# A change to a kernel

A Trainium2 kernel in raw Bass. Each change is traced through the code before it is run; then its result is given, and at the end why.

## The inputs

From the reference program:

~~~python
D_MODEL = 2048
BATCH = 1
SEQ = 256
DEPTH = 1
FOX_HEADS = 8
FOX_HEAD_DIM = 128
FOX_BLOCK = 128
GDN_HEADS = 8
GDN_HEAD_DIM = 128
GDN_CONV = 4
GDN_CHUNK = 64
MLSTM_HEADS = 8
MLSTM_QK_DIM = 64
MLSTM_V_DIM = 128
MLSTM_CHUNK = 64
D_FF = 5632
FFN_CONV = 3
N_BRANCH = 3
EPS = 1e-6
FOX_W = FOX_HEADS * FOX_HEAD_DIM
GDN_W = GDN_HEADS * GDN_HEAD_DIM
MLSTM_QK_W = MLSTM_HEADS * MLSTM_QK_DIM
MLSTM_V_W = MLSTM_HEADS * MLSTM_V_DIM
IN_SPLITS = (
    ("fox_q", FOX_W), ("fox_k", FOX_W), ("fox_v", FOX_W), ("fox_f", FOX_HEADS),
    ("gdn_qkv", 3 * GDN_W), ("gdn_z", GDN_W), ("gdn_b", GDN_HEADS), ("gdn_a", GDN_HEADS),
    ("ml_q", MLSTM_QK_W), ("ml_k", MLSTM_QK_W), ("ml_v", MLSTM_V_W),
    ("ml_i", MLSTM_HEADS), ("ml_f", MLSTM_HEADS), ("ml_o", MLSTM_V_W),
    ("gate", N_BRANCH * D_MODEL),
)
D_IN = sum(w for _, w in IN_SPLITS)
kernel_name = "hybrid_fox_gdn_mlstm_convffn"
_drawn_inputs = setup_inputs
def setup_inputs(seed: int = 0) -> dict:
    key = jax.random.key(seed)
    ks = jax.random.split(key, 24)
    f32 = jnp.float32
    resid = (2 * DEPTH) ** -0.5
    def nrm(k, shape, scale):
        return jax.random.normal(k, shape, f32) * scale
    dt = jnp.exp(jax.random.uniform(ks[6], (DEPTH, GDN_HEADS), f32, np.log(1e-3), np.log(1e-1)))
    return {
        "x": nrm(ks[0], (BATCH, SEQ, D_MODEL), 1.0),
        "norm_mix_g": 1.0 + nrm(ks[1], (DEPTH, D_MODEL), 0.02),
        "w_in": nrm(ks[2], (DEPTH, D_MODEL, D_IN), D_MODEL ** -0.5),
        "fox_f_bias": 3.0 + nrm(ks[3], (DEPTH, FOX_HEADS), 0.5),
        "gdn_conv_w": nrm(ks[4], (DEPTH, GDN_CONV, 3 * GDN_W), GDN_CONV ** -0.5),
        "gdn_a_log": jnp.log(jax.random.uniform(ks[5], (DEPTH, GDN_HEADS), f32, 1.0, 16.0)),
        "gdn_dt_bias": dt + jnp.log(-jnp.expm1(-dt)),
        "gdn_norm_g": 1.0 + nrm(ks[7], (DEPTH, GDN_HEAD_DIM), 0.02),
        "ml_i_bias": nrm(ks[8], (DEPTH, MLSTM_HEADS), 0.1),
        "ml_f_bias": jax.random.uniform(ks[9], (DEPTH, MLSTM_HEADS), f32, 3.0, 6.0),
        "ml_norm_g": 1.0 + nrm(ks[10], (DEPTH, MLSTM_V_DIM), 0.02),
        "gate_bias": nrm(ks[11], (DEPTH, N_BRANCH * D_MODEL), 0.01),
        "w_fox_proj": nrm(ks[12], (DEPTH, FOX_W, D_MODEL), FOX_W ** -0.5),
        "w_gdn_proj": nrm(ks[13], (DEPTH, GDN_W, D_MODEL), GDN_W ** -0.5),
        "w_ml_proj": nrm(ks[14], (DEPTH, MLSTM_V_W, D_MODEL), MLSTM_V_W ** -0.5),
        "w_out": nrm(ks[15], (DEPTH, D_MODEL, D_MODEL), D_MODEL ** -0.5 * resid),
        "norm_ffn_g": 1.0 + nrm(ks[16], (DEPTH, D_MODEL), 0.02),
        "w_up": nrm(ks[17], (DEPTH, D_MODEL, 2 * D_FF), D_MODEL ** -0.5),
        "ffn_conv_w": nrm(ks[18], (DEPTH, FFN_CONV, 2 * D_FF), FFN_CONV ** -0.5),
        "w_down": nrm(ks[19], (DEPTH, D_FF, D_MODEL), D_FF ** -0.5 * resid),
        "norm_final_g": 1.0 + nrm(ks[20], (D_MODEL,), 0.02),
    }
def setup_inputs(seed=0):
    import zlib
    import numpy as np
    out = dict(_drawn_inputs(seed))
    spreads = {}
    factors = {'gdn_norm_g': 28.934,
     'ml_i_bias': 64.0,
     'ml_norm_g': 36.689,
     'gate_bias': 8.0,
     'norm_ffn_g': 5.637,
     'norm_final_g': 23.796,
     'fox_f_bias': 26.544,
     'w_fox_proj': 2.902}
    for name, (base, spread) in spreads.items():
        noise = np.random.default_rng([zlib.crc32(name.encode()), seed]).standard_normal(out[name].shape)
        drawn = base * np.exp(spread * noise) if base else spread * noise
        out[name] = __import__('jax').numpy.asarray(drawn.astype(out[name].dtype))
    for name, factor in factors.items():
        out[name] = (out[name] * factor).astype(out[name].dtype)
    return out
~~~

## The kernel

This version passes the check below. Parts that the changes do not touch are left out, as marked.

~~~python
from contextlib import ExitStack
import concourse.bass as bass
from concourse import mybir
ALU = mybir.AluOpType
ACT = mybir.ActivationFunctionType
AX = mybir.AxisListType
F32 = mybir.dt.float32
F32R = mybir.dt.float32r
P = 128
SEQ = 256
D = 2048
KT = D // P
NT = SEQ // P
# ... lines 14 to 17 left out
FF = 5632
FKT = FF // P
# ... lines 20 to 25 left out
SLOTS = 4
CHUNK = 1024
# ... lines 28 to 46 left out
N3 = N2 + 2 * KT
N4 = N3 + 8 * (FF // 256)
N5 = N4 + 2 * FKT
# ... lines 50 to 54 left out
def plan_items():
# ... lines 56 to 66 left out
    for tt in range(NT):
# ... lines 68 to 89 left out
    for kt in range(NT):
# ... lines 91 to 102 left out
    for tt in range(NT):
# ... lines 104 to 111 left out
    for tt in range(NT):
# ... lines 113 to 132 left out
    order = sorted(range(len(out)), key=lambda k: (min(out[k][0], N1 - 1), out[k][0], k))
# ... lines 134 to 136 left out
def hybrid_layer_kernel(nc, x, norm_mix_g, w_in, fox_f_bias, gdn_conv_w, gdn_a_log, gdn_dt_bias, gdn_norm_g,
# ... lines 138 to 140 left out
    with ctx:
        cursor = [nc.sbuf_base + (-nc.sbuf_base) % 2048]
        def small(name, shape, dt=F32):
            n = 4
            for s in shape[1:]:
                n *= s
            at = cursor[0]
            cursor[0] += n + (-n) % 64
            return nc.alloc_sbuf_tensor_at(name, shape, dt, offset=at)
# ... lines 150 to 153 left out
        ident = small("ident", [P, P])
# ... lines 155 to 198 left out
        fmax = small("fmax", [P, 2, 2, 4])
        fsum = small("fsum", [P, 2, 2, 4])
        ss = small("ss", [P, 4, H])
        rstd = small("rstd", [P, 4, H])
# ... lines 203 to 208 stand in the diff
        def part(name, unit, shape, dt=F32, skip=0):
            n = 4
            for s in shape[1:]:
                n *= s
# ... lines 213 to 215 left out
        x_in = part("x_in", 20, [P, NT, D])
        x_sq = part("x_sq", 14, [P, D])
        xg = part("xg", 4, [P, NT, D])
        g_row = part("g_row", 2, [1, D])
# ... lines 220 to 269 left out
        x1 = part("x1", 4, [P, NT, D])
# ... lines 271 to 274 left out
        junk = part("junk", 0, [P, D])
        xs = part("xs", 20, [P, NT, D])
        gffn = part("gffn", 16, [P, D])
        gfin = part("gfin", 24, [P, D])
        ps = ctx.enter_context(nc.psum_tensor("ps", [P, 8, 512], F32))
        def sem(name):
            return ctx.enter_context(nc.semaphore(name))
        def per_slot(name):
            return [sem(f"{name}{s}") for s in range(SLOTS)]
        raw_loaded, hi_ready, lo_ready, chunk_used = (
# ... lines 285 to 288 left out
        names = """ml_zero vs_ready rows_loaded g_loaded g_spread small_loaded x_again gffn_loaded gfin_loaded stored consts rows_turned cols_ready
            sums_ready rstd_ready xs_ready xt_written xt_hi xt_ready
# ... lines 291 to 294 left out
            egq_raw qg_ready coef_in coef_exp coef_ready vb_ready kg_ready st_ready
            mf_raw mf_ready smax_ready p_exp p_ready foxhi_ready
            me_copied me_masked mrow_ready mstat_in mstat_exp mstat_ready mtail_in mtail_exp kw_ready
            mt_raw mt_masked mt_exp mstate_ready
# ... lines 299 to 305 stand in the diff
        xt_first = [sem(f"xt_first{tt}") for tt in range(NT)]
        pair_read = [sem(f"pair_read{p}") for p in range(2)]
        up_read = [sem(f"up_read{p}") for p in range(2)]
        block = ctx.enter_context(nc.Block())
        def load(sp, c, it, dst, src):
            s = c % SLOTS
            if c >= SLOTS:
                sp.wait_ge(lo_ready[s], c // SLOTS + it)
            sp.dma_start(dst, src).then_inc(raw_loaded[s], 16)
        def split_hi(act, c, it=0):
            s, n = c % SLOTS, (640 if c == SMALL else CHUNK)
            act.wait_ge(raw_loaded[s], 16 * (c // SLOTS + 1) + (32 if s == SMALL % SLOTS and c >= SMALL else 0) + 16 * it)
            if c >= SLOTS:
                act.wait_ge(chunk_used[s], c // SLOTS + it)
            act.activation(w_hi[:, s, 0:n], raw[:, s, 0:n], ACT.Copy).then_inc(hi_ready[s], 1)
        def split_lo(eng, c, it=0):
            s, n = c % SLOTS, (640 if c == SMALL else CHUNK)
            eng.wait_ge(hi_ready[s], c // SLOTS + 1 + it)
            eng.tensor_tensor(w_lo[:, s, 0:n], raw[:, s, 0:n], w_hi[:, s, 0:n],
                              ALU.subtract).then_inc(lo_ready[s], 1)
        def on_pool(c):
            return c % SLOTS == SLOTS - 1
        def chunk_done(eng, c, it=0):
            eng.wait_ge(chunk_used[c % SLOTS], c // SLOTS + 1 + it)
        def item_written(eng, k):
            eng.wait_ge(item_done[k % 2], k // 2 + 1)
        def item_read(eng, name, *args):
            k = ITEM[name, args]
            eng.wait_ge(item_free[k % 2], k // 2 + 1)
        def units_read(eng, kind):
            for u, unit_ in enumerate(UNITS):
                if unit_[0] == kind:
                    eng.wait_ge(pair_free[u % 2], u // 2 + 1)
# ... lines 339 to 353 stand in the diff
        def first_bank(tt, half):
            return {(0, 0): 4, (1, 0): 0, (0, 1): 6, (1, 1): 4}[tt, half]
        def turned_first(tt, half):
            return (xnT[:, 8 * half:8 * half + 8, tt * P:tt * P + P], xnT[:, 8 * half:8 * half + 8, SEQ + tt * P:SEQ + tt * P + P],
                    ps[:, first_bank(tt, half):first_bank(tt, half) + 2, :].rearrange("p b (k d) -> p (b k) d", d=P))
# ... lines 359 to 376 left out
        def _(sp):
# ... lines 378 to 385 left out
            def load_first(c):
                u, t = CHUNKS[c]
                kind, col, _ = UNITS[u]
                if c == SMALL:
                    s = c % SLOTS
                    sp.wait_ge(lo_ready[s], c // SLOTS)
                    r0 = raw[:, s, 0:640].rearrange("p (t n) -> p t n", n=40)
                    for at, n, dst in ((FOX_F, 8, 0), (GDN_B, 16, 8), (ML_I, 16, 24)):
                        sp.dma_start(r0[:, :, dst:dst + n], w[:, :, at:at + n]).then_inc(raw_loaded[s], 16)
                    return
                if UNIT_CHUNKS[kind] <= 4:
                    src, n = (w_br[0] if kind == "proj" else w)[:, 4 * t:4 * t + 4, col:col + 256], 256
                else:
                    src, n = w[:, 2 * t:2 * t + 2, col:col + 512], 512
# ... lines 400 to 414 left out
            def bias(dst, src):
                sp.dma_start(dst, src.partition_broadcast(P) if src.ndim == 1 else
                             src[0, :].partition_broadcast(P)).then_inc(S["small_loaded"], 16)
# ... lines 418 to 439 left out
            sp.dma_start(x1[:, :, :], xf).then_inc(S["x_again"], 16)
            sp.dma_start(gffn[:, :], norm_ffn_g[0, :].partition_broadcast(P)).then_inc(S["gffn_loaded"], 16)
            wo = w_out.rearrange("a k n -> (a k) n")
            with sp.Fori(1, KT // 2 + 1) as i:
                for j in range(4):
                    load(sp, N2 + j, i - 1, raw[:, (N2 + j) % SLOTS, :],
                         wo[bass.ds(i * 256 + (128 * (j // 2) - 256), P), CHUNK * (j % 2):CHUNK * (j % 2) + CHUNK])
            wu = w_up.rearrange("a (t p) n -> p (a t) n", p=P)
            with sp.Fori(1, FF // 512 + 1) as i:
                for j in range(16):
                    v, side_, t = j // 8, 1 - j // 4 % 2, j % 4
                    load(sp, N3 + j, i * 4 - 4, raw[:, (N3 + j) % SLOTS, :].rearrange("p (t n) -> p t n", n=256),
                         wu[:, 4 * t:4 * t + 4, bass.ds(i * 512 + (FF * side_ + 256 * v - 512), 256)])
            sp.dma_start(gfin[:, :], norm_final_g.partition_broadcast(P)).then_inc(S["gfin_loaded"], 16)
            wd = w_down.rearrange("a k n -> (a k) n")
            with sp.Fori(1, FKT // 2 + 1) as i:
                for j in range(4):
# ... lines 457 to 471 stand in the diff
                return pe.matmul(o, l, r, start=start, stop=stop)
            def columns(c, it, xh, kt0, nkt, b0):
                s = c % SLOTS
                pe.wait_ge(hi_ready[s], c // SLOTS + 1 + it)
                for t in range(4):
                    for b in range(2):
                        at = t * 256 + b * P
                        mm(ps[:, b0 + b, :], w_hi[:, s, at:at + P], xh[:, kt0 + t, :], kt0 + t == 0, False)
                pe.wait_ge(lo_ready[s], c // SLOTS + 1 + it)
# ... lines 481 to 484 left out
                last.then_inc(chunk_used[s], 1)
            def three(o, xh, tt, s, lo, hi, start, stop):
                mm(o, xh[:, tt * P:tt * P + P], w_hi[:, s, lo:hi], start, False)
                mm(o, xh[:, tt * P:tt * P + P], w_lo[:, s, lo:hi], False, False)
                return mm(o, xh[:, SEQ + tt * P:SEQ + tt * P + P], w_hi[:, s, lo:hi], False, stop)
# ... lines 490 to 494 left out
            def tokens(c, kt0, b0):
# ... lines 496 to 500 left out
                pe.wait_ge(lo_ready[s], c // SLOTS + 1)
# ... lines 502 to 504 left out
                last.then_inc(chunk_used[s], 1)
            def row_chunk(c, it, x, first, tiles=(0, 1), free=None):
                s, half = c % SLOTS, (c - N2) % 2
                pe.wait_ge(hi_ready[s], c // SLOTS + 1 + it)
                for tt in tiles:
                    if tt == tiles[1] and free is not None:
                        pe.wait_ge(*free)
                    for q in range(2):
                        high_two(ps[:, 4 * tt + 2 * half + q, :], x, tt, s, 512 * q, 512 * q + 512, first)
                pe.wait_ge(lo_ready[s], c // SLOTS + 1 + it)
                for tt in tiles:
                    for q in range(2):
# ... lines 517 to 537 stand in the diff
                return last
            def item(k):
                _, name, args = ITEMS[k]
                if k >= 2:
                    pe.wait_ge(item_free[k % 2], k // 2)
# ... lines 543 to 554 left out
                elif name == "turn":
                    g, = args
                    pe.wait_ge(S["silu_ready"], g + 1)
                    for b in range(2):
                        for tt in range(NT):
                            if g < 4:
                                src = query(tt)[:, 2 * g + b, :]
                            elif g < 8:
                                src = gk[:, 2 * (g - 4) + b, tt * P:tt * P + P]
                            else:
                                src = vT[:, b, tt * P:tt * P + P]
# ... lines 566 to 632 left out
                elif name == "fbc":
                    kt, = args
# ... lines 635 to 716 left out
                elif name in ("gout", "mout"):
                    half, = args
                    pe.wait_ge(S["gy_ready" if name == "gout" else "my_ready"], 2)
                    src = gvt if name == "gout" else mv
# ... lines 721 to 734 left out
            def turn_first(n):
                tt, half = FIRST[n]
                pe.wait_ge(S["xs_ready"], (1, 3, 3, 4)[n])
                if n == 3:
                    pe.wait_ge(xt_first[0], 1)
                for t in range(8):
                    kt = 8 * half + t
                    last = pe.transpose(ps[:, first_bank(tt, half) + t // 4, (t % 4) * P:(t % 4) * P + P],
                                        xg[:, tt, kt * P:kt * P + P], ident[:, :])
                last.then_inc(S["xt_written"], 1)
# ... lines 745 to 747 left out
            for c, (u, t) in enumerate(CHUNKS):
# ... lines 749 to 751 left out
                if kind == "small":
                    s, b0 = c % SLOTS, 2 * (u % 2)
                    pe.wait_ge(lo_ready[s], c // SLOTS + 1)
# ... lines 755 to 757 left out
                    last.then_inc(chunk_used[s], 1)
# ... lines 759 to 799 left out
            for j in range(2 * KT - 4):
                if j in (0, 4, 12, 20):
                    pe.wait_ge(S["side_ready"], (j + 4) // 8 + 1)
                if j < 4:
                    row_chunk(N2 + j, 0, side[:, j // 2, :], j < 2, (1, 0),
                              (pair_read[1], 2 * (GROUPS // 2) + 1) if j == 0 else None)
# ... lines 806 to 829 stand in the diff
                row_chunk(N4 + j, 0, side[:, j // 2, :], j < 2, (0, 1), (up_read[1], FF // 512 + 1) if j == 0 else None)
            def ring_round(i, n):
                for j in range(n):
                    if j % 4 == 0:
                        pe.wait_ge(S["side_ready"], i * RING + (7 + j // 4))
                    row_chunk(N4 + 4 + j, i * RING, xnT[:, j // 2, :], False)
            with pe.Fori(0, DOWN_ROUNDS - 1) as i:
                ring_round(i, 4 * RING)
            ring_round(DOWN_ROUNDS - 1, 4 * RING - 4)
            last_rows(N5 - 4, xnT[:, 2 * RING - 2:2 * RING, :], 6 + FKT // 2 - 1)
        @block.scalar
        def _(act):
            order = [0]
            def chain(ins):
                order[0] += 1
                ins.then_inc(S["act_chain"], 1)
                act.wait_ge(S["act_chain"], order[0])
            def f(o, i, fn, **kw):
                return act.activation(o, i, fn, **kw)
            def flat(ap):
                return ap.rearrange("p h d -> p (h d)")
            def first_sums(tt, half):
                act.wait_ge(x_loaded[2 * tt + half], 16)
                chain(f(x_sq[:, 0:CHUNK], x_in[:, tt, CHUNK * half:CHUNK * half + CHUNK], ACT.Square,
                        accum_out=ss[:, 0, 2 * tt + half:2 * tt + half + 1]))
                if half == 0:
                    chain(f(start_b[:, tt:tt + 1], ss[:, 0, 2 * tt:2 * tt + 1], ACT.Identity, scale=1.0 / D, bias=eps_c[:, 0:1]))
                else:
                    f(rstd[:, 0, tt:tt + 1], ss[:, 0, 2 * tt + 1:2 * tt + 2], ACT.Sqrt, scale=1.0 / D,
                      bias=start_b[:, tt:tt + 1]).then_inc(S["sums_ready"], 1)
            def first_hi(n):
                act.wait_ge(S["xt_written"], n + 1)
                hi, _, src = turned_first(*FIRST[n])
                f(hi, src, ACT.Copy).then_inc(S["xt_hi"], 1)
            def out_hi(k, half, y, col, ready):
                item_written(act, k)
                o = pair(k).rearrange("p a (h d) -> p (a h) d", d=SEQ)
                f(y[:, 4 * half:4 * half + 4, 0:SEQ], o, ACT.Identity,
                  **({"scale": cols[:, col:col + 1], "bias": 0.0} if col is not None else {"bias": 0.0})).then_inc(S[ready], 1)
            def item(k):
# ... lines 870 to 872 left out
                if name == "turn":
                    g, = args
                    item_written(act, k)
                    dst = (sq if g < 4 else gkt if g < 8 else gvt)[:, :, 2 * (g % 4):2 * (g % 4) + 2, :]
                    f(dst.rearrange("p t h d -> p h t d"), o[:, 0, :].rearrange("p (h t d) -> p h t d", h=2, t=2),
                      ACT.Square if g < 4 else ACT.Copy).then_inc(free, 1)
# ... lines 879 to 888 left out
                elif name == "wt":
                    tt, = args
                    item_written(act, k)
                    f(wq[:, tt, :, 0:4:3, :], o.rearrange("p b (h l) -> p h b l", l=L), ACT.Copy,
                      scale=-1.0).then_inc(free, 1)
# ... lines 894 to 903 left out
                elif name in ("s0", "s1"):
# ... lines 905 to 907 left out
                    for h in range(4):
                        last = f(p[:, hg, h, :], p[:, hg, h, :], ACT.Exp, bias=fmax[:, hg, b, h:h + 1],
                                 accum_out=fsum[:, hg, b, h:h + 1])
# ... lines 911 to 944 left out
            def unit(u):
# ... lines 946 to 957 left out
                elif kind == "gdn":
                    act.wait_ge(S["conv_ready"], g + 1)
                    src = acc[:, :, :]
                    if g < 4:
                        dst, src = query_pair(2 * g), src.rearrange("p h (t l) -> p h t l", t=NT)
                    elif g < 8:
                        dst = gk[:, 2 * (g % 4):2 * (g % 4) + 2, :]
                    else:
                        if g > 8:
                            item_read(act, "turn", g - 1)
                        dst = vT[:, :, :]
# ... lines 969 to 971 left out
                elif kind in ("foxv", "mlv", "z", "mlo"):
# ... lines 973 to 977 left out
                    dst = {"foxv": fv, "mlv": mv, "z": z, "mlo": mo}[kind]
# ... lines 979 to 985 left out
            def step(name, n):
                if name == "k_square":
                    act.wait_ge(S["norm_in"], 1)
                    item_read(act, "turn", 7)
                    for tt in range(NT):
                        f(sq[:, tt, :, :], gkt[:, tt, :, :], ACT.Square).then_inc(S["sq_ready"], 1)
                elif name == "norm_root":
                    act.wait_ge(S["norm_in"], n + 1)
                    f(rn[:, n, :, :], rn[:, n, :, :], ACT.Sqrt).then_inc(S["norm_root"], 1)
# ... lines 995 to 998 left out
                elif name == "gdn_square":
# ... lines 1000 to 1003 left out
                    f(osq[:, :, :], gvt[:, n, :, :], ACT.Square).then_inc(S["gsq_in"], 1)
                elif name == "gdn_root":
                    act.wait_ge(S["groot_in"], 1)
                    f(rstd[:, 2:4, :], rstd[:, 2:4, :], ACT.Sqrt).then_inc(S["groot_done"], 1)
                elif name == "ml_square":
                    act.wait_ge(S["msq_in"], n + 1)
                    f(osq[:, :, :], mv[:, n, :, :], ACT.Square).then_inc(S["msq_done"], 1)
                elif name == "ml_root":
                    act.wait_ge(S["mroot_in"], 1)
                    f(rstd[:, 2:4, :], rstd[:, 2:4, :], ACT.Sqrt).then_inc(S["mroot_done"], 1)
# ... lines 1014 to 1043 left out
            def gates_round(i, last=False):
# ... lines 1045 to 1048 left out
                for q in range(4):
                    for t in range(6):
                        split_hi(act, c + SLOTS, i * 6)
                        if t == 3:
                            act.wait_ge(S["gate_in"], i * 4 + (GROUPS + q + 1))
                            for b in range(2):
                                ins = f(g_sig[:, b, :], g_sum[:, b, :], ACT.Sigmoid,
                                        bias=cols[:, bass.ds(i * 4 + (48 + 16 * (q % 2) + 2 * (q // 2) + b), 1)])
                            ins.then_inc(S["gate_sig"], 1)
                        if last and q == 3 and t == 4:
                            chunk_done(act, N2 - 3)
                            act.wait_ge(S["y_ready"], GROUPS + 24)
                            mixed_hi(0)
                        c += 1
            with act.Fori(0, GROUPS // 2 - 1) as i:
                gates_round(i)
            gates_round(GROUPS // 2 - 1, last=True)
            mixed_hi(1)
# ... lines 1067 to 1096 stand in the diff
                    f(side[:, :, 0:SEQ], hT[:, 0:2, :], ACT.Copy).then_inc(S["side_hi"], 1)
                for v in range(2):
                    for j in range(8):
                        split_hi(act, N3 + 8 * v + j + SLOTS, i * 4)
                        if j == 4:
                            act.wait_ge(S["gate_conv"], i * 2 + (v + 1))
                            f(usil[:, :, :], uacc[:, 0, :, :], ACT.Silu).then_inc(S["up_silu"], 1)
            with act.Fori(0, FF // 512 - 1) as i:
                up_round(i)
            up_round(FF // 512 - 1, last=True)
            with act.Fori(0, DOWN_ROUNDS) as i:
                for j in range(4 * RING):
                    split_hi(act, N4 + SLOTS + j, i * RING)
                    if j % 4 == 0:
                        b = j // 4
                        chunk_done(act, N4 + j - 1, i * RING)
                        if b == 0:
# ... lines 1114 to 1120 stand in the diff
            def chain(ins):
                order[0] += 1
                ins.then_inc(S["dve_chain"], 1)
                dve.wait_ge(S["dve_chain"], order[0])
            tt_ = dve.tensor_tensor
            def first_scale(tt, half):
                if half == 0:
                    dve.wait_ge(S["sums_ready"], tt + 1)
                    chain(dve.reciprocal(rstd[:, 0, tt:tt + 1], rstd[:, 0, tt:tt + 1]))
                dve.wait_ge(S["g_spread"], 2 * half + 2)
                at = slice(CHUNK * half, CHUNK * half + CHUNK)
                dve.scalar_tensor_tensor(xg[:, tt, at], x_in[:, tt, at], rstd[:, 0, tt:tt + 1],
                                         ps[:, 6 - 4 * half:8 - 4 * half, :].rearrange("p b n -> p (b n)"),
                                         ALU.mult, ALU.mult).then_inc(S["xs_ready"], 1)
            def first_lo(n):
                dve.wait_ge(S["xt_hi"], n + 1)
                hi, lo, src = turned_first(*FIRST[n])
                tt_(lo, src, hi, ALU.subtract).then_inc(xt_first[FIRST[n][0]], 1)
            def columns_of_rows():
# ... lines 1140 to 1143 left out
                dve.tensor_copy(fcc[:, 256:264], ps[:, 5, 0:8]).then_inc(S["cols_ready"], 1)
# ... lines 1145 to 1156 left out
            def item(k):
# ... lines 1158 to 1166 left out
                elif name == "gam":
                    tt, = args
                    item_written(dve, k)
                    tt_(ed[:, tt, :, :], oh, over_free(cum[:, tt, 0, :], P), ALU.subtract).then_inc(S["gam_raw"], 1)
# ... lines 1171 to 1215 left out
                elif name == "o":
# ... lines 1217 to 1219 left out
                    if tt == 0:
                        r, after = chunk_rows(0)[0], chunk_rows(1)[0]
# ... lines 1222 to 1237 left out
                elif name == "fbc":
                    kt, = args
# ... lines 1240 to 1387 left out
            def unit(u):
# ... lines 1389 to 1411 left out
                elif kind in ("foxqk", "mlqk"):
# ... lines 1413 to 1416 left out
                    dst = ((fq, fk) if kind == "foxqk" else (mq, mk))[g // n][:, 2 * (g % n):2 * (g % n) + 2, :]
# ... lines 1418 to 1490 left out
            for p in range(2):
                dve.sem_inc(pair_read[p], 1)
                dve.sem_inc(up_read[p], 1)
# ... lines 1494 to 1506 left out
            for c, (u, t) in enumerate(CHUNKS):
# ... lines 1508 to 1517 left out
                while k < len(ITEMS) and ITEMS[k][0] == c:
# ... lines 1519 to 1526 left out
                    if ITEMS[k][1] == "pv" and ITEMS[k][2] == (1,):
                        tt_(vs[:, :, :], i_pre, bc_, ALU.subtract).then_inc(S["vs_ready"], 1)
# ... lines 1529 to 1531 left out
            def side_lo(n, x, src):
                dve.wait_ge(S["side_hi"], n)
                tt_(x[:, :, SEQ:2 * SEQ], src, x[:, :, 0:SEQ], ALU.subtract).then_inc(S["side_ready"], 1)
# ... lines 1535 to 1562 left out
            with dve.Fori(0, GROUPS // 2 - 1) as i:
                gates_round(i)
            gates_round(GROUPS // 2 - 1, last=True)
            for n in range(4):
                mixed_lo(n)
            with dve.Fori(0, KT // 2 - 1) as i:
# ... lines 1569 to 1603 stand in the diff
                    side_lo(6, side, hT[:, 0:2, :])
                for v in range(2):
                    for j in range(8):
                        c = N3 + 8 * v + j
                        w = j // 4
                        if j % 4 == 3:
                            chunk_done(dve, c, i * 4)
                            both_parts(upre[:, w, :, 2:2 + SEQ], 4 * v + 2 * w).then_inc(up_read[v] if w else S["gate_pre"], 1)
                        if not on_pool(c + SLOTS):
                            split_lo(dve, c + SLOTS, i * 4)
                        if j % 4 == 3:
                            if w == 0:
                                dve.wait_ge(S["gate_pre"], i * 2 + (v + 1))
                            else:
                                dve.wait_ge(up_read[v], i + 2)
                            for tap in (2, 1, 0):
                                for b in range(2):
                                    at = i * 4 + (tap * 2 * FKT + FKT * (1 - w) + 2 * v + b)
                                    cw = fcc[:, bass.ds(at, 1)]
                                    src = upre[:, w, b, tap:tap + SEQ]
                                    if tap == 2:
                                        ins = dve.tensor_scalar(uacc[:, w, b, :], src, cw, None, ALU.mult)
                                    else:
                                        ins = dve.scalar_tensor_tensor(uacc[:, w, b, :], src, cw, uacc[:, w, b, :], ALU.mult, ALU.add)
                                if tap:
                                    ins.then_inc(S["up_tap"], 1)
                                    dve.wait_ge(S["up_tap"], i * 8 + (4 * v + 2 * w + 3 - tap))
                                elif w == 0:
                                    ins.then_inc(S["gate_conv"], 1)
                                else:
                                    ins.then_inc(S["u_conv"], 1)
                                    dve.wait_ge(S["u_conv"], i * 2 + (v + 1))
                            if w:
                                dve.wait_ge(S["up_silu"], i * 2 + (v + 1))
                                tt_(hT[:, bass.ds(i * 4 + 2 * v, 2), :], uacc[:, 1, :, :], usil[:, :, :], ALU.mult).then_inc(S["h_ready"], 1)
            with dve.Fori(0, FF // 512 - 1) as i:
                up_round(i)
            up_round(FF // 512 - 1, last=True)
            with dve.Fori(0, DOWN_ROUNDS) as i:
                for j in range(4 * RING):
                    if not on_pool(N4 + SLOTS + j):
                        split_lo(dve, N4 + SLOTS + j, i * RING)
                    if j % 4 == 1:
                        b = j // 4
# ... lines 1648 to 1654 stand in the diff
            def chain(ins):
                order[0] += 1
                ins.then_inc(S["pool_chain"], 1)
                pool.wait_ge(S["pool_chain"], order[0])
# ... lines 1659 to 1661 left out
            pool.memset(eps_c[:, 0:1], EPS)
            pool.memset(eps_c[:, 1:2], 1.0)
            chain(pool.memset(bias5[:, :, :], 0.0))
            chain(pool.memset(ident[:, :], 0.0))
# ... lines 1666 to 1696 left out
            pool.tensor_tensor(ident_c[:, :], ident[:, 0:L], ident[:, L:P], ALU.add).then_inc(S["ident_ready"], 1)
# ... lines 1698 to 1753 left out
            for c in range(N1):
                if on_pool(c + SLOTS):
                    split_lo(pool, c + SLOTS)
                while k < len(ITEMS) and ITEMS[k][0] == c:
                    item(k)
                    k += 1
            assert on_pool(N3 + 2)
            def rounds(first, n, per):
                with pool.Fori(0, n) as i:
# ... lines 1763 to 1787 stand in the diff
_OUTS = [((1, SEQ, D), 'float32')]
def kernel(**inputs):
    import numpy as _np
    import concourse.bacc as _bacc
# ... lines 1792 to 1805 left out
~~~

## The check

Each version is built for the chip and then run in the instruction-level simulator with its race detector on. The run must end, and the outputs must be finite and agree with the reference within bounds. A version can fail by a data race, a semaphore race, a deadlock, NaN or inf, wrong values, a read of memory that it has not written, or a refusal by the build. The simulator fills memory that was never written with NaN and refuses most reads of bytes that still belong to an earlier tile.

## Change 1, to the kernel above

~~~diff
--- before.py
+++ after.py
@@ -203,6 +203,7 @@
         eps_c = small("eps_c", [P, 2])
         spare = small("spare", [P, 2])
         norm_b = small("norm_b", [P, 2, NT])
+        norm_c = small("norm_c", [P, 2])
         start_b = small("start_b", [P, NT])
         ident_c = small("ident_c", [P, L])
         arena = cursor[0] + (-cursor[0]) % 1024
@@ -299,7 +300,7 @@
             gsq_in gsq_done groot_in groot_done gy_ready ghi_ready msq_in msq_done mroot_in mroot_done my_ready
             mhi_ready
             gate_in gate_sig y_ready side_hi side_ready side_used
-            quarter_done x1_ready xs_pool gate_pre up_tap gate_conv u_conv up_silu h_ready
+            quarter_done block_done x1_ready xg_ready xs_pool xs_act gate_pre up_tap gate_conv u_conv up_silu h_ready
             """.split()
         S = {n: sem(n) for n in names}
         x_loaded = [sem(f"x_loaded{n}") for n in range(2 * NT)]
@@ -339,15 +340,20 @@
         def pair(k):
             b = 4 + 2 * (k % 2)
             return ps[:, b:b + 2, :]
-        def quarter_written(eng, p, c0, tt, half):
-            if tt == 0:
-                eng.wait_ge(S["quarter_done"], 2 * p + half + 1)
+        PIECES = ((0, 0, 1024), (0, 1024, D), (1, 0, 1024), (1, 1024, 1536), (1, 1536, D))
+        def piece_written(eng, p, c0, k):
+            if k < 2:
+                eng.wait_ge(S["quarter_done"], 2 * p + k + 1)
+            elif k == 3:
+                eng.wait_ge(S["block_done"], p + 1)
             else:
-                chunk_done(eng, c0 + 2 + half)
-        TURNS = ((0, 0), (0, 1), (1, 0), (1, 1), (0, 2), (1, 2), (0, 3), (1, 3))
+                chunk_done(eng, c0 + (2 if k == 2 else 3))
+        TURNS = tuple((tt, n) for n in range(4) for tt in range(NT))
         def turned(tt, n, lo=0):
             return (xnT[:, 4 * n:4 * n + 4, lo + tt * P:lo + tt * P + P],
-                    ps[:, 4 * tt + n, :].rearrange("p (k d) -> p k d", d=P))
+                    ps[:, turn_bank(tt, n), :].rearrange("p (k d) -> p k d", d=P))
+        def turn_bank(tt, n):
+            return 4 + 2 * (n % 2) + tt
         FIRST = ((0, 0), (1, 0), (0, 1), (1, 1))
         def g_bank(b):
             return ps[:, 6 + b if b < 2 else b, :]
@@ -457,15 +463,11 @@
                     load(sp, N4 + j, i - 1, raw[:, (N4 + j) % SLOTS, :],
                          wd[bass.ds(i * 256 + (128 * (j // 2) - 256), P), CHUNK * (j % 2):CHUNK * (j % 2) + CHUNK])
             of = out.rearrange("b (t p) d -> p (b t) d", p=P)
-            sp.wait_ge(S["xs_ready"], 9)
-            sp.wait_ge(S["xs_pool"], 3)
-            sp.dma_start(of[:, 0, :], xs[:, 0, :]).then_inc(S["stored"], 16)
-            sp.wait_ge(S["xs_ready"], 11)
-            sp.dma_start(of[:, 1, 0:1024], xs[:, 1, 0:1024]).then_inc(S["stored"], 16)
-            sp.wait_ge(S["xs_ready"], 12)
-            sp.wait_ge(S["xs_pool"], 4)
-            sp.dma_start(of[:, 1, 1024:D], xs[:, 1, 1024:D]).then_inc(S["stored"], 16)
-            sp.wait_ge(S["stored"], 16 * 3)
+            for tt, a, b, done, n in ((0, 0, 1024, "xs_ready", 11), (0, 1024, D, "xs_act", 2), (1, 0, 1024, "xs_ready", 12),
+                                      (1, 1024, 1536, "xs_act", 3), (1, 1536, D, "xs_ready", 13)):
+                sp.wait_ge(S[done], n)
+                sp.dma_start(of[:, tt, a:b], xs[:, tt, a:b]).then_inc(S["stored"], 16)
+            sp.wait_ge(S["stored"], 16 * 5)
         @block.tensor
         def _(pe):
             def mm(o, l, r, start=True, stop=True):
@@ -517,21 +519,28 @@
                         last = low_one(ps[:, 4 * tt + 2 * half + q, :], x, tt, s, 512 * q, 512 * q + 512, False)
                 last.then_inc(chunk_used[s], 1)
             def last_rows(c0, x2, n):
-                order = [(0, k2, half) for k2 in range(2) for half in range(2)]
-                order += [(1, k2, half) for half in range(2) for k2 in range(2)]
-                for tt, k2, half in order:
+                for k2, half in ((0, 0), (0, 1), (1, 0), (1, 1)):
                     c = c0 + 2 * k2 + half
                     s = c % SLOTS
-                    if tt == 0:
-                        pe.wait_ge(S["side_ready"], n)
-                        pe.wait_ge(lo_ready[s], c // SLOTS + 1)
+                    pe.wait_ge(S["side_ready"], n)
+                    pe.wait_ge(lo_ready[s], c // SLOTS + 1)
                     for q in range(2):
-                        last = three(ps[:, 4 * tt + 2 * half + q, :], x2[:, k2, :], tt, s,
-                                     512 * q, 512 * q + 512, False, k2 == 1)
-                    if tt == 1:
-                        last.then_inc(chunk_used[s], 1)
-                    elif k2 == 1:
+                        last = three(ps[:, 2 * half + q, :], x2[:, k2, :], 0, s, 512 * q, 512 * q + 512, False, k2 == 1)
+                    if k2 == 1:
                         last.then_inc(S["quarter_done"], 1)
+                for k2 in range(2):
+                    s = (c0 + 2 * k2) % SLOTS
+                    for q in range(2):
+                        last = three(ps[:, 4 + q, :], x2[:, k2, :], 1, s, 512 * q, 512 * q + 512, False, k2 == 1)
+                    last.then_inc(chunk_used[s], 1)
+                for q in range(2):
+                    for k2 in range(2):
+                        s = (c0 + 2 * k2 + 1) % SLOTS
+                        last = three(ps[:, 6 + q, :], x2[:, k2, :], 1, s, 512 * q, 512 * q + 512, False, k2 == 1)
+                        if q == 1:
+                            last.then_inc(chunk_used[s], 1)
+                    if q == 0:
+                        last.then_inc(S["block_done"], 1)
             def spread(oh, vec):
                 for h in range(H):
                     last = pe.transpose(oh[:, h, :], vec[:, h:h + 1].to_broadcast([P, P]), ident[:, :])
@@ -806,24 +815,30 @@
                 else:
                     row_chunk(N2 + j, 0, xnT[:, j // 2, :], False)
             last_rows(N3 - 4, xnT[:, KT - 2:KT, :], 5)
-            for tt in range(NT):
-                pe.wait_ge(S["x1_ready"], 2 * tt + 2)
-                for n in range(4):
-                    if tt == 0:
-                        pe.wait_ge(*((S["xs_ready"], 5) if n < 2 else (S["xs_pool"], 1)))
-                    else:
-                        pe.wait_ge(*((S["xs_ready"], 6 + n) if n < 3 else (S["xs_pool"], 2)))
-                    for t in range(4):
-                        kt = 4 * n + t
-                        last = pe.transpose(ps[:, 4 * tt + n, t * P:t * P + P], xs[:, tt, kt * P:kt * P + P], ident[:, :])
-                    last.then_inc(S["xt_written"], 1)
-            with pe.Fori(0, FF // 512) as i:
+            def turn_rows_again(tt, n):
+                pe.wait_ge(S["x1_ready"], 3 if n == 0 else 5)
+                if n >= 2:
+                    pe.wait_ge(S["xt_ready"], 2 * (n - 2) + tt + 1)
+                if tt == 0 and n >= 2:
+                    pe.wait_ge(S["xs_act"], 1)
+                else:
+                    pe.wait_ge(S["xs_ready"], {(0, 0): 5, (0, 1): 7, (1, 0): 6, (1, 1): 8, (1, 2): 9, (1, 3): 10}[tt, n])
+                for t in range(4):
+                    kt = 4 * n + t
+                    last = pe.transpose(ps[:, turn_bank(tt, n), t * P:t * P + P], xs[:, tt, kt * P:kt * P + P], ident[:, :])
+                last.then_inc(S["xt_written"], 1)
+            def up_round(i, first=False):
                 for v in range(2):
                     pe.wait_ge(up_read[v], i + 1)
                     for j in range(8):
-                        if v == 0 and j < 4:
-                            pe.wait_ge(S["xt_ready"], (3, 4, 6, 8)[j])
+                        if first and v == 0 and j < 4:
+                            for tt in range(NT):
+                                turn_rows_again(tt, j)
+                            pe.wait_ge(S["xt_ready"], 2 * j + 2)
                         columns(N3 + 8 * v + j, i * 4, xnT, 4 * (j % 4), KT, 4 * v + 2 * (j // 4))
+            up_round(0, first=True)
+            with pe.Fori(1, FF // 512) as i:
+                up_round(i)
             pe.wait_ge(up_read[0], FF // 512 + 1)
             pe.wait_ge(S["side_ready"], 6)
             for j in range(4):
@@ -1067,30 +1082,45 @@
             mixed_hi(2)
             act.wait_ge(S["y_ready"], GROUPS + 32)
             mixed_hi(3)
-            def norm_rows(p, after):
+            def square(p, k):
+                tt, a, b = PIECES[k]
+                total = ss[:, 1, 4 * p + k:4 * p + k + 1] if k < 4 else ss[:, 0, 4 + p:5 + p]
+                act.wait_ge(S["x1_ready"], 5 * p + k + 1)
+                chain(f(junk[:, 0:b - a], x1[:, tt, a:b], ACT.Square, accum_out=total))
+                return total
+            def norm_first(p):
                 f(spare[:, :], eps_c[:, :], ACT.Sqrt)
-                for tt in range(NT):
-                    sums = ss[:, 1, 4 * p + 2 * tt:4 * p + 2 * tt + 2]
-                    for half in range(2):
-                        act.wait_ge(S["x1_ready"], 4 * p + 2 * tt + half + 1)
-                        chain(f(junk[:, 0:CHUNK], x1[:, tt, CHUNK * half:CHUNK * half + CHUNK], ACT.Square,
-                                accum_out=sums[:, half:half + 1]))
-                        if half == 0:
-                            chain(f(norm_b[:, p, tt:tt + 1], sums[:, 0:1], ACT.Identity, scale=1.0 / D, bias=eps_c[:, 0:1]))
-                    f(rstd[:, 1, 2 * p + tt:2 * p + tt + 1], sums[:, 1:2], ACT.Sqrt, scale=1.0 / D,
-                      bias=norm_b[:, p, tt:tt + 1]).then_inc(S["sums_ready"], 1)
-                    if tt == 0:
-                        after()
+                total = square(p, 0)
+                chain(f(norm_b[:, p, 0:1], total, ACT.Identity, scale=1.0 / D, bias=eps_c[:, 0:1]))
+                total = square(p, 1)
+                f(rstd[:, 1, 2 * p:2 * p + 1], total, ACT.Sqrt, scale=1.0 / D, bias=norm_b[:, p, 0:1]).then_inc(S["sums_ready"], 1)
+            def scale_late(p):
+                act.wait_ge(S["rstd_ready"], 2 * p + 1)
+                act.wait_ge(S["xs_pool"], p + 1)
+                f(xs[:, 0, 1024:D], xs[:, 0, 1024:D], ACT.Identity, scale=rstd[:, 1, 2 * p:2 * p + 1], bias=0.0).then_inc(S["xs_act"], 1)
+            def norm_second(p):
+                total = square(p, 2)
+                chain(f(norm_b[:, p, 1:2], total, ACT.Identity, scale=1.0 / D, bias=eps_c[:, 0:1]))
+                if p:
+                    scale_late(p)
+                total = square(p, 3)
+                chain(f(norm_c[:, p:p + 1], total, ACT.Identity, scale=1.0 / D, bias=norm_b[:, p, 1:2]))
+                total = square(p, 4)
+                f(rstd[:, 1, 2 * p + 1:2 * p + 2], total, ACT.Sqrt, scale=1.0 / D, bias=norm_c[:, p:p + 1]).then_inc(S["sums_ready"], 1)
             with act.Fori(0, KT // 2 - 1) as i:
                 for j in range(4):
                     split_hi(act, N2 + SLOTS + j, i)
-            norm_rows(0, lambda: [split_hi(act, N3), split_hi(act, N3 + 2)])
-            for n, (tt, b) in enumerate(TURNS):
-                act.wait_ge(S["xt_written"], 4 + 4 * tt + b + 1)
-                dst, src = turned(tt, b)
+            norm_first(0)
+            split_hi(act, N3)
+            norm_second(0)
+            for k, (tt, n) in enumerate(TURNS):
+                act.wait_ge(S["xt_written"], 4 + k + 1)
+                dst, src = turned(tt, n)
                 f(dst, src, ACT.Copy).then_inc(S["xt_hi"], 1)
-                if n in (2, 3):
-                    split_hi(act, N3 + 2 * n - 3)
+                if k == 0:
+                    scale_late(0)
+                elif tt == 1 and n < 3:
+                    split_hi(act, N3 + n + 1)
             def up_round(i, last=False):
                 if last:
                     act.wait_ge(S["h_ready"], 1)
@@ -1114,7 +1144,11 @@
                             act.wait_ge(S["h_ready"], FF // 256)
                         f(xnT[:, 2 * b:2 * b + 2, 0:SEQ], hT[:, bass.ds(i * (2 * RING) + (2 + 2 * b), 2), :],
                           ACT.Copy).then_inc(S["side_hi"], 1)
-            norm_rows(1, lambda: None)
+            norm_first(1)
+            norm_second(1)
+            act.wait_ge(S["rstd_ready"], 4)
+            act.wait_ge(S["xs_pool"], 3)
+            f(xs[:, 1, 1024:1536], xs[:, 1, 1024:1536], ACT.Identity, scale=rstd[:, 1, 3:4], bias=0.0).then_inc(S["xs_act"], 1)
         @block.vector
         def _(dve):
             order = [0]
@@ -1569,35 +1603,55 @@
                 for j in range(4):
                     if not on_pool(N2 + SLOTS + j):
                         split_lo(dve, N2 + SLOTS + j, i)
-            def add_quarter(p, c0, tt, half):
-                quarter_written(dve, p, c0, tt, half)
-                x = x1[:, tt, CHUNK * half:CHUNK * half + CHUNK]
-                tt_(x, x, ps[:, 4 * tt + 2 * half:4 * tt + 2 * half + 2, :].rearrange("p a b -> p (a b)"),
+            def add_piece(p, c0, k):
+                piece_written(dve, p, c0, k)
+                tt, a, b = PIECES[k]
+                x = x1[:, tt, a:b]
+                tt_(x, x, ps[:, 4 * tt + a // 512:4 * tt + b // 512, :].rearrange("p a b -> p (a b)"),
                     ALU.add).then_inc(S["x1_ready"], 1)
-            def norm_rows(p, c0, before_last):
-                add_quarter(p, c0, 0, 0)
-                for tt in range(NT):
-                    add_quarter(p, c0, tt, 1)
-                    if tt == 0:
-                        add_quarter(p, c0, 1, 0)
-                    else:
-                        before_last()
-                    dve.wait_ge(S["sums_ready"], 2 + 2 * p + tt + 1)
-                    r = rstd[:, 1, 2 * p + tt:2 * p + tt + 1]
-                    dve.reciprocal(r, r).then_inc(S["rstd_ready"], 1)
-                    dve.wait_ge(S["rstd_ready"], 2 * p + tt + 1)
-                    for a, b in (((0, 1024),), ((0, 512), (512, 1024), (1024, 1536)))[tt]:
-                        dve.scalar_tensor_tensor(xs[:, tt, a:b], x1[:, tt, a:b], r, (gfin if p else gffn)[:, a:b],
-                                                 ALU.mult, ALU.mult).then_inc(S["xs_ready"], 1)
+            def root(p, tt):
+                dve.wait_ge(S["sums_ready"], 2 + 2 * p + tt + 1)
+                r = rstd[:, 1, 2 * p + tt:2 * p + tt + 1]
+                dve.reciprocal(r, r).then_inc(S["rstd_ready"], 1)
+            def weigh(p, tt, a, b, k):
+                dve.wait_ge(S["x1_ready"], 5 * p + k)
+                chain(tt_(xs[:, tt, a:b], x1[:, tt, a:b], (gfin if p else gffn)[:, a:b], ALU.mult))
+            def scale(p, tt, a, b):
+                dve.wait_ge(S["rstd_ready"], 2 * p + tt + 1)
+                return dve.tensor_scalar(xs[:, tt, a:b], xs[:, tt, a:b], rstd[:, 1, 2 * p + tt:2 * p + tt + 1], None,
+                                         ALU.mult).then_inc(S["xs_ready"], 1)
+            def weigh_and_scale(p, tt, a, b):
+                dve.wait_ge(S["rstd_ready"], 2 * p + tt + 1)
+                dve.scalar_tensor_tensor(xs[:, tt, a:b], x1[:, tt, a:b], rstd[:, 1, 2 * p + tt:2 * p + tt + 1],
+                                         (gfin if p else gffn)[:, a:b], ALU.mult, ALU.mult).then_inc(S["xs_ready"], 1)
+            def turn_lo(tt, n):
+                dve.wait_ge(S["xt_hi"], 4 + 2 * n + tt + 1)
+                dst, src = turned(tt, n, SEQ)
+                tt_(dst, src, turned(tt, n)[0], ALU.subtract).then_inc(S["xt_ready"], 1)
+            def norm_start(p, c0):
+                add_piece(p, c0, 0)
+                add_piece(p, c0, 1)
+                weigh(p, 0, 0, 1024, 1)
+                dve.sem_inc(S["xg_ready"], 1)
+                add_piece(p, c0, 2)
+                root(p, 0)
+                add_piece(p, c0, 3)
             dve.wait_ge(S["x_again"], 16)
             dve.wait_ge(S["gffn_loaded"], 16)
-            norm_rows(0, N3 - 4, lambda: split_lo(dve, N3))
-            for n, (tt, b) in enumerate(TURNS):
-                dve.wait_ge(S["xt_hi"], 4 + n + 1)
-                dst, src = turned(tt, b, SEQ)
-                tt_(dst, src, turned(tt, b)[0], ALU.subtract).then_inc(S["xt_ready"], 1)
-                if n in (2, 3):
-                    split_lo(dve, N3 + 2 * n - 3)
+            norm_start(0, N3 - 4)
+            scale(0, 0, 0, 512)
+            add_piece(0, N3 - 4, 4)
+            split_lo(dve, N3)
+            root(0, 1)
+            weigh_and_scale(0, 1, 0, 512)
+            turn_lo(0, 0)
+            scale(0, 0, 512, 1024)
+            turn_lo(1, 0)
+            for n in range(1, 4):
+                weigh_and_scale(0, 1, 512 * n, 512 * n + 512)
+                turn_lo(0, n)
+                split_lo(dve, N3 + n)
+                turn_lo(1, n)
             chain(dve.memset(upre[:, :, :, 0:2], 0.0))
             def up_round(i, last=False):
                 if last:
@@ -1648,7 +1702,15 @@
                         side_lo(i * RING + (7 + b), xnT[:, 2 * b:2 * b + 2, :],
                                 hT[:, bass.ds(i * (2 * RING) + (2 + 2 * b), 2), :])
             dve.wait_ge(S["gfin_loaded"], 16)
-            norm_rows(1, N5 - 4, lambda: None)
+            norm_start(1, N5 - 4)
+            scale(1, 0, 0, 1024)
+            dve.wait_ge(S["xs_ready"], 11)
+            dve.sem_inc(S["xg_ready"], 1)
+            add_piece(1, N5 - 4, 4)
+            weigh(1, 1, 0, 1024, 3)
+            root(1, 1)
+            scale(1, 1, 0, 1024)
+            weigh_and_scale(1, 1, 1536, D)
         @block.gpsimd
         def _(pool):
             order = [0]
@@ -1763,25 +1825,19 @@
                     for j in range(per):
                         if on_pool(first + j + SLOTS):
                             split_lo(pool, first + j + SLOTS, i * (per // SLOTS))
-            def scale_tile(p, tt):
-                a = (1024, 1536)[tt]
-                o = xs[:, tt, a:D]
-                pool.wait_ge(S["x1_ready"], 4 * p + 2 * tt + 2)
-                chain(pool.tensor_tensor(o, x1[:, tt, a:D], (gfin if p else gffn)[:, a:D], ALU.mult))
-                pool.wait_ge(S["rstd_ready"], 2 * p + tt + 1)
-                r = rstd[:, 1, 2 * p + tt:2 * p + tt + 1]
-                pool.tensor_tensor(o, o, r.to_broadcast([P, D - a]), ALU.mult).then_inc(S["xs_pool"], 1)
+            def weigh(p, tt, a, b, k, n):
+                pool.wait_ge(S["x1_ready"], 5 * p + k)
+                pool.wait_ge(S["xg_ready"], n)
+                pool.tensor_tensor(xs[:, tt, a:b], x1[:, tt, a:b], (gfin if p else gffn)[:, a:b], ALU.mult).then_inc(S["xs_pool"], 1)
             rounds(N1, GROUPS // 2, 24)
             rounds(N2, KT // 2 - 1, 4)
             pool.wait_ge(S["gffn_loaded"], 16)
-            scale_tile(0, 0)
-            split_lo(pool, N3 + 2)
-            scale_tile(0, 1)
+            weigh(0, 0, 1024, D, 2, 1)
             rounds(N3, FF // 512, 16)
             rounds(N4, FKT // 2 - 1, 4)
             pool.wait_ge(S["gfin_loaded"], 16)
-            for tt in range(NT):
-                scale_tile(1, tt)
+            weigh(1, 0, 1024, D, 2, 2)
+            weigh(1, 1, 1024, 1536, 4, 3)
 _INS = ['x', 'norm_mix_g', 'w_in', 'fox_f_bias', 'gdn_conv_w', 'gdn_a_log', 'gdn_dt_bias', 'gdn_norm_g',
         'ml_i_bias', 'ml_f_bias', 'ml_norm_g', 'gate_bias', 'w_fox_proj', 'w_gdn_proj', 'w_ml_proj',
         'w_out', 'norm_ffn_g', 'w_up', 'ffn_conv_w', 'w_down', 'norm_final_g']
~~~

### Trace

1. Hunks, in order.
 - Allocation: `norm_c` [P,2] is added.
 - Semaphores: `block_done`, `xg_ready` and `xs_act` are new.
 - Helpers: `PIECES` splits tile 1's last half into two 512-column pieces. `TURNS` becomes (0,0),(1,0),(0,1),… and transposes move to `turn_bank` = 4+2*(n%2)+tt.
 - SP: five stores on xs_ready 11/12/13 and xs_act 2/3.
 - PE: `last_rows` is reordered, and the transposes move into a peeled first `up_round`.
 - ACT: five squares per pass, `scale_late`, new places for `split_hi`.
 - DVE: `add_piece`, `weigh`, `scale`, `turn_lo`; it also takes `split_lo(N3+2)`.
 - Pool: only weighs, and its N3+2 split is gone.

2. `last_rows`, PSUM. Tile 0 fills banks 0-3 and raises `quarter_done` at k2=1 for half 0, then half 1. Tile 1's half 0 fills banks 4,5 with k2=0 then k2=1, raising chunk_used for c0 and c0+2. Then q=0 (bank 6) takes c0+1 and c0+3 and raises `block_done`; q=1 (bank 7) raises chunk_used for c0+1 and c0+3. Each chunk is released once, at its last read. `add_piece` reads banks 0:2, 2:4, 4:6, 6:7, 7:8, waiting on quarter_done 2p+1, 2p+2, chunk c0+2, block_done p+1, chunk c0+3. The Trainium skill's TensorE page has matmuls completing in program order, so each increment covers its banks. Bank 7 may be written while DVE reads bank 6, which are different banks.

3. Do the transposes overwrite unread sums? (0,0) and (1,0) use banks 4,5 and wait x1_ready 3, which is piece 2 added. For n=1, banks 6,7 wait x1_ready 5. For n=2, bank 4 waits xt_ready 1 and bank 5 waits 2; for n=3, bank 6 waits 3 and bank 7 waits 4. `turn_lo` runs (0,0),(1,0),(0,1),… so the k-th increment is the right one, and it follows `xt_hi`, hence both reads. The old list (3,4,6,8) with eight increments shows that xt_ready starts at zero. The v=0 columns use banks 0-3, whose pieces 0 and 1 are added by x1_ready 3. The v=1 columns use banks 4-7 after xt_ready 8. No overlap remains.

4. Counts on xs_ready, base 4: `scale(0,0,0,512)` 5, tile 1 block 0 gives 6, `scale` 512:1024 gives 7, then blocks 1,2,3 of tile 1 give 8,9,10. The PE table {5,7,6,8,9,10} matches. Pass 1: 11 is tile 0 0:1024, 12 is tile 1 0:1024, 13 is 1536:D. xs_act: 1 in pass 0, 2 at `scale_late(1)`, 3 at the final activation on 1024:1536. The stores agree and cover every column. Total stored is 80 = 16*5.

5. ACT and DVE in pass 0. Could they wait in a ring? DVE adds 0,1, weighs, adds 2, then `root(0,0)` needs sums_ready 3, which `norm_first` gives after x1_ready 2. ACT then does `split_hi(N3)`, needing slot c0 freed by PE; PE needs neither. DVE adds 3, scales, adds 4, splits N3 (hi already issued), then `root(0,1)` needs sums_ready 4, from squares at x1_ready 3,4,5. All are earlier on DVE.

6. The interleaved turns, run by hand. PE turns (0,0),(1,0); ACT gives xt_hi 5, then `scale_late(0)` (rstd_ready 1, xs_pool 1, both independent of PE), then xt_hi 6 and `split_hi(N3+1)`. DVE gives xt_ready 1 and 2. PE runs columns(N3), turns (0,1),(1,1). DVE: block 1, `turn_lo(0,1)`, `split_lo(N3+1)` with hi from k=1, `turn_lo(1,1)`. PE passes xt_ready 4. For n=2, `split_lo(N3+2)` needs hi from k=3; for n=3, N3+3 needs k=5. Each is ahead of its reader, so the chain drains.

7. Does moving N3+2 from Pool to DVE race on lo_ready[3]? `assert on_pool(N3 + 2)` puts it in slot 3. DVE's increment follows hi_ready, which follows raw_loaded, which follows SP's wait on lo_ready[3] including Pool's last increment. Pool's next, N3+6, waits a later hi_ready, behind a load that waited for DVE's increment. The two engines' increments are ordered both ways, and w_lo's old readers are covered by chunk_used inside `split_hi`.

8. Pool and scaled data. xg_ready goes 1 in pass 0, 2 in `norm_start(1)`, 3 after xs_ready 11; Pool waits 1,2,3. x1_ready waits are 2, 7, 9, and the ninth add is piece 3 of pass 1, exactly 1024:1536. xs_pool reaches 1,2,3, as ACT expects. `sem_inc` is a sequencer increment and not by itself a completion signal, but the data are covered by x1_ready on the adds, and Pool's xs columns differ from DVE's.

9. Pass 1 order. ACT's `scale_late(1)` sits before square 3: it needs rstd_ready 3 and xs_pool 2. DVE's `root(1,0)` needs sums_ready 5 from `norm_first(1)`; Pool needs nothing from ACT. Square 4 needs x1_ready 10, added after DVE's wait for its own xs_ready 11. `root(1,1)` needs sums_ready 6. No ring.

10. Same-engine hazards. `weigh` is chained before `scale` reads xs; `root` and its users wait rstd_ready; `weigh_and_scale` in tile 1 waits rstd_ready, which follows squares of all tile 1 pieces and so all x1 adds. ACT chains totals and biases. The variance is eps + three terms through norm_b and `norm_c`, each scaled 1/D, so eps enters once. `ss[:, 0, 4+p]` lies outside the first pass's columns 0-3. Another use of those two columns would stand in lines left out.

11. Earlier writes to xs: `weigh` now writes xs[0,0:1024] after piece 0, while PE still runs tile 1. PE then reads xnT and w_hi/w_lo. xnT lives beside xs during the turns, so they cannot alias. In pass 1, hT's copies precede the side_ready that PE waited for. Other arena aliases are in omitted lines.

12. Legality and space. Identity with an SBUF scale column and bias 0.0 already appears in `out_hi`; no Pool operand is in PSUM. `norm_c` takes 64 bytes, possibly moving the arena by 1 KiB; neither that total nor the semaphore total can be formed. PE's peeled `up_round(0)` plus Fori from 1 gives waits i+1 = 1,2,…,11 on up_read, unchanged.

13. Nothing found fails. The riskiest new access is the transpose into banks 4-7 shared with tile 1's sums and earlier turns; it is closed by the x1_ready 3/5 wait and `pe.wait_ge(S["xt_ready"], 2 * (n - 2) + tt + 1)`. The forecast is a pass, with residual doubt about omitted aliases and totals.

Verdict before the run: it passes the check (chance of passing: 85 in 100).

### Result

The version passed the check. It also gave the right result on a Trainium2 chip.

## Why change 1 passed

A near version failed with a data race:

~~~text
RaceCondition: Single-core race (core 0)
READ(x1_163) without proper synchronization with prior op WRITE(x1_163) which is DVE instruction #701, but this READ is only synchronized with DVE instructions through #700.
Prior Instruction I-10780 : DVE TensorTensor wait:S[quarter_done]>=1 out=[dt.float32@x1_163_set:[[4096, 128], [1, 1024]]] in=[dt.float32@x1_163_set:[[4096, 128], [1, 1024]], dt.float32@ps_set:[[4096, 128], [1, 1024]]] op=AluOpType.add  update:S[x1_ready]++1
[cut]
~~~

From that version to this one:

~~~diff
--- before.py
+++ after.py
@@ -1614,5 +1614,6 @@
                 r = rstd[:, 1, 2 * p + tt:2 * p + tt + 1]
                 dve.reciprocal(r, r).then_inc(S["rstd_ready"], 1)
-            def weigh(p, tt, a, b):
+            def weigh(p, tt, a, b, k):
+                dve.wait_ge(S["x1_ready"], 5 * p + k)
                 chain(tt_(xs[:, tt, a:b], x1[:, tt, a:b], (gfin if p else gffn)[:, a:b], ALU.mult))
             def scale(p, tt, a, b):
@@ -1631,5 +1632,5 @@
                 add_piece(p, c0, 0)
                 add_piece(p, c0, 1)
-                weigh(p, 0, 0, 1024)
+                weigh(p, 0, 0, 1024, 1)
                 dve.sem_inc(S["xg_ready"], 1)
                 add_piece(p, c0, 2)
@@ -1707,5 +1708,5 @@
             dve.sem_inc(S["xg_ready"], 1)
             add_piece(1, N5 - 4, 4)
-            weigh(1, 1, 0, 1024)
+            weigh(1, 1, 0, 1024, 3)
             root(1, 1)
             scale(1, 1, 0, 1024)
~~~

The place where it could most easily break is `weigh` on DVE. `norm_start` issues `add_piece(p, c0, 0)`, `add_piece(p, c0, 1)`, then `weigh(p, 0, 0, 1024, 1)`, which reads the 1024 columns of `x1` that the first add wrote. Both are on one engine, and the only wait issued between them without this change is `quarter_done`, which PE raises and which says nothing about the first add. The passing version has `dve.wait_ge(S["x1_ready"], 5 * p + k)`: with p=0, k=1 it waits for 1, the first add's own increment.

The message names that write: DVE TensorTensor on `x1`, 1024 columns, `wait:S[quarter_done]>=1`, `update:S[x1_ready]++1`, so p=0 and piece 0. The reader is cut off, but the lines that differ change only the wait of the DVE multiply in `weigh`. Of the other printed readers of those columns, ScalarE's `square` waits on `x1_ready`, and the second pass's add comes after DVE's wait on `sums_ready`, which follows that square. Hunks 1 and 2 give it that wait.

The rule comes from the message, and the Trainium skill's VectorE page agrees: the drain does not make a same-engine read-after-write safe. That page also measured that one intervening DVE operation removes the stale read, and the second add stands between. Whether the near version would go wrong on a chip is not run.

The trace in hindsight. No step decided the real risk. Step 10 checks "`weigh` is chained before `scale` reads xs" but never the add before `weigh`, and step 13 names the transposes as riskiest. Step 6's "both independent of PE" holds for PE's turns only, since both counts follow adds that wait on `quarter_done`, which PE raises. Step 10's "`root` and its users wait rstd_ready" is right of the users alone: `root` waits on `sums_ready` and raises `rstd_ready`. Step 8's "Pool's xs columns differ from DVE's" holds within a pass only; in pass 0 DVE writes tile 1's 1024:1536, which Pool writes in pass 1. The other counts recompute: waits 2, 7, 9; 80 stored; `up_read` 1 to 11.

Steps 10 to 12 leave the use of `ss`, the arena aliases and the space and semaphore totals to omitted lines; step 11's claim that xnT and xs do not alias is an inference. The pass settles these for the build and the simulator, and the right result on the chip for that run.

To carry over. When an in-place add on VectorE is followed by another VectorE read of the same columns, check that a wait on the completion count of that add or of a later VectorE compute instruction, or an explicit drain, stands between them; a wait on another engine's semaphore in between orders them only if that increment itself follows a wait that covers the add.
